# A change to a kernel

A Trainium2 kernel in raw Bass. Each change is traced through the code before it is run; then its result is given, and at the end why.

## The inputs

From the reference program:

~~~python
D_MODEL = 2048
BATCH = 1
SEQ = 256
DEPTH = 2
N_MIXERS = 2
PLE_DIM = 256
CONV_K = 31
FFN_CONV_K = 3
D_FF = 5632
DIFF_HEAD_DIM = 128
DIFF_HEADS = D_MODEL // (2 * DIFF_HEAD_DIM)
Q_BLOCK = 128
N_CONV_LAYERS = (DEPTH + 1) // 2
N_ATTN_LAYERS = DEPTH // 2
RMS_EPS = 1e-6
LN_EPS = 1e-5
MASK_VALUE = -1e30
kernel_name = "hybrid_conformer_conv_diff_attn_convffn"
_drawn_inputs = setup_inputs
def setup_inputs(seed: int = 0) -> dict:
    key = jax.random.key(seed)
    ks = jax.random.split(key, 32)
    D, F, dh = D_MODEL, D_FF, DIFF_HEAD_DIM
    na, nb = N_CONV_LAYERS, N_ATTN_LAYERS
    nrm = lambda k, shape, s: jax.random.normal(k, shape, jnp.float32) * s
    gain = lambda k, shape: 1.0 + 0.05 * jax.random.normal(k, shape, jnp.float32)
    return {
        "x": nrm(ks[0], (BATCH, SEQ, D), 1.0),
        "p": nrm(ks[1], (DEPTH, BATCH, SEQ, PLE_DIM), 1.0),
        "pre_mix_g": gain(ks[2], (DEPTH, D)),
        "post_mix_g": gain(ks[3], (DEPTH, D)),
        "conv_w_pw1": nrm(ks[4], (na, D, 2 * D), D ** -0.5),
        "conv_b_pw1": nrm(ks[5], (na, 2 * D), 0.02),
        "conv_w_dw": nrm(ks[6], (na, CONV_K, D), CONV_K ** -0.5),
        "conv_b_dw": nrm(ks[7], (na, D), 0.02),
        "conv_ln_g": gain(ks[8], (na, D)),
        "conv_ln_b": nrm(ks[9], (na, D), 0.02),
        "conv_w_pw2": nrm(ks[10], (na, D, D), D ** -0.5),
        "conv_b_pw2": nrm(ks[11], (na, D), 0.02),
        "attn_w_qkv": nrm(ks[12], (nb, D, 3 * D), D ** -0.5),
        "attn_lambda_q1": nrm(ks[13], (nb, dh), 0.1),
        "attn_lambda_k1": nrm(ks[14], (nb, dh), 0.1),
        "attn_lambda_q2": nrm(ks[15], (nb, dh), 0.1),
        "attn_lambda_k2": nrm(ks[16], (nb, dh), 0.1),
        "attn_subln_g": gain(ks[17], (nb, 2 * dh)),
        "attn_w_o": nrm(ks[18], (nb, D, D), D ** -0.5),
        "pre_ffn_g": gain(ks[19], (DEPTH, D)),
        "post_ffn_g": gain(ks[20], (DEPTH, D)),
        "ffn_w_in": nrm(ks[21], (DEPTH, D, 2 * F), D ** -0.5),
        "ffn_w_dw": nrm(ks[22], (DEPTH, FFN_CONV_K, 2 * F), FFN_CONV_K ** -0.5),
        "ffn_w_out": nrm(ks[23], (DEPTH, F, D), F ** -0.5),
        "ple_pre_g": gain(ks[24], (DEPTH, D)),
        "ple_w_gate": nrm(ks[25], (DEPTH, D, D), D ** -0.5),
        "ple_b_gate": nrm(ks[26], (DEPTH, D), 0.02),
        "ple_w_proj": nrm(ks[27], (DEPTH, PLE_DIM, D), PLE_DIM ** -0.5),
        "ple_post_g": gain(ks[28], (DEPTH, D)),
    }
def setup_inputs(seed=0):
    import zlib
    import numpy as np
    out = dict(_drawn_inputs(seed))
    spreads = {}
    factors = {'attn_lambda_q1': 64.0,
     'attn_lambda_k1': 54.752,
     'attn_subln_g': 2.691,
     'ple_pre_g': 4.48,
     'ple_b_gate': 24.143,
     'attn_lambda_q2': 6.281,
     'attn_lambda_k2': 6.853}
    for name, (base, spread) in spreads.items():
        noise = np.random.default_rng([zlib.crc32(name.encode()), seed]).standard_normal(out[name].shape)
        drawn = base * np.exp(spread * noise) if base else spread * noise
        out[name] = __import__('jax').numpy.asarray(drawn.astype(out[name].dtype))
    for name, factor in factors.items():
        out[name] = (out[name] * factor).astype(out[name].dtype)
    return out
~~~

## The kernel

This version passes the check below. Parts that the changes do not touch are left out, as marked.

~~~python
import math
from contextlib import ExitStack
import concourse.bass as bass
from concourse import mybir
F32 = mybir.dt.float32
F32R = mybir.dt.float32r
ALU = mybir.AluOpType
ACT = mybir.ActivationFunctionType
AX_X = mybir.AxisListType.X
P = 128
RING = 4
UNIT_KT = 2
UNIT_N = 512
PAIR_N = UNIT_N // 2
# ... lines 15 to 19 left out
        self.sem, self.n, self.loop = sem, 0, None
# ... lines 21 to 33 left out
def trunk(nc, t, out):
    D = t["x"].shape[2]
    T = t["x"].shape[1]
    FF = t["ffn_w_out"].shape[1]
    DEPTH = t["p"].shape[0]
    PLE = t["p"].shape[3]
    CK = t["conv_w_dw"].shape[1]
    FK = t["ffn_w_dw"].shape[1]
    DH = t["attn_lambda_q1"].shape[1]
    HEADS = D // (2 * DH)
    KT = D // P
    FT = FF // P
    HALVES = T // P
    NC = D // UNIT_N
    UPC = KT // UNIT_KT
    FUPC = FT // UNIT_KT
    PIECES = NC * HALVES
    assert (DH, HALVES, FK, PLE, UPC, FUPC, DEPTH) == (P, 2, 3, 2 * P, 8, 22, 2)
    LAMBDA_INIT = 0.8 - 0.6 * math.exp(-0.3 * 1)
    SCALE = DH ** -0.5
    CH_GLU, CH_FFN, CH_QK = D // PAIR_N, FF // PAIR_N, D // PAIR_N
    ACT_PAIRS = 5
    PE_TAPS = 14
    WARM_UP, MIX_WARM, TURN_WARM = 6, ((5, 4), (2, 5)), 4
    CLOSING = 3
    QUICK = {"mix0": 0, "ple0": 1, "mix1": 2}
# ... lines 60 to 65 stand in the diff
    place, UNITS = {}, 0
    for name, units in (("pw2", NC * UPC),
                        ("up0", CH_FFN * UPC), ("down0", NC * FUPC), ("proj0", NC - EARLY[0]), ("gate0", UPC), ("gates0", (NC - 1) * UPC),
                        ("early1", EARLY[1]), ("qk", CH_QK * UPC), ("v", NC * UPC), ("wo", NC * UPC),
                        ("up1", CH_FFN * UPC), ("down1", NC * FUPC), ("proj1", NC - EARLY[1]), ("gate1", UPC), ("gates1", (NC - 1) * UPC)):
        place[name] = UNITS
        UNITS += units
    made_before, chunks = {}, 0
    for name in place:
        stage = name.rstrip("01")
        if name == "pw2" or stage in ("down", "gate", "early", "proj", "gates", "v", "wo"):
            made_before[name] = chunks
            chunks += {"gate": 1, "gates": NC - 1, "early1": EARLY[1], "proj": NC - EARLY[1]}.get(name if name == "early1" else stage, NC)
    sets_before = {"up0": 0, "qk": CH_FFN, "up1": CH_FFN + CH_QK}
    ADD = {"mix0": 0, "ffn0": 1, "ple0": 2, "mix1": 3, "ffn1": 4, "ple1": 5}
    LEFT = {"ln": 0, "ffn0": 1, "ple0": 2, "mix1": 3, "attn": 4, "ffn1": 5, "ple1": 6}
    HNORM = {"mix0": 0, "ffn0": 1, "ple0": 2, "mix1": 3, "ffn1": 4, "ple1": 5}
    ON_PE = (0, 2, 1)
    ON_DVE = (4, 6, 3, 5, 7)
    BLOCKS, PV_LAG = HEADS * HALVES, 6
    STEPS = BLOCKS + 2
    V_START = 2
    BPC = BLOCKS // NC
    V_POS = [V_START + a * (NC * UPC - 2 - V_START) // (STEPS - 1) for a in range(STEPS)]
    V_NEW = [b - a for a, b in zip([0] + V_POS, V_POS)]
    V_COPY = {next(a for a in range(STEPS) if V_POS[a] >= UPC * (c + 1)): c for c in range(NC - 1)}
    arena = -(-nc.sbuf_base // 32) * 32
    SLOT = 4096
    top = [arena + 4 * FT * 2 * T]
# ... lines 95 to 103 left out
    raw = sb("raw", [P, RING, UNIT_KT, UNIT_N])
    w_hi = sb("w_hi", [P, RING, UNIT_KT, UNIT_N], F32R)
    w_lo = sb("w_lo", [P, RING, UNIT_KT, UNIT_N], F32R)
# ... lines 107 to 109 left out
    p_x = sb("p_x", [P, PLE // P, 2, T], F32R)
# ... lines 111 to 127 left out
    col_at, groups = {}, []
    def group(parts, of):
        start = sum(g[1] for g in groups if g[2] == of)
# ... lines 131 to 134 left out
        groups.append((parts, rows, of, start))
# ... lines 136 to 139 left out
            group([(f"ffn_tap{layer}{tap}", rows_of(t["ffn_w_dw"][layer, tap:tap + 1]))]
                  + [("ple_pre_g", rows_of(t["ple_pre_g"]))] * (layer == tap == 0), "cols")
    for tap in range(0, CK, P // KT):
        group([(f"conv_tap{tap}", rows_of(t["conv_w_dw"][0, tap:min(tap + P // KT, CK)]))], "conv")
    n_of = {of: sum(g[1] for g in groups if g[2] == of) for of in ("cols", "conv")}
    n_parts = sum(len(g[0]) for g in groups)
    cols = sb("cols", [P, n_of["cols"]])
    EXT, TILE4 = 4 * (T + FK - 1), 4 * T
    work = top[0]
    top[0] += 4 * (EXT + TILE4 + 4 * T) + 32
    def tenant(at, name, shape, dt=F32):
        assert at % 32 == 0
        return nc.alloc_sbuf_tensor_at(name, shape, dt, offset=at)
    ext = tenant(work, "ext", [P, 4, T + FK - 1])
    acc = tenant(work + 4 * EXT, "acc", [P, 4, T])
    sil = tenant(work + 4 * (EXT + TILE4), "sil", [P, 2, T])
    prod = tenant(work + 4 * (EXT + TILE4 + 2 * T), "prod", [P, 2, T])
    gain = tenant(work, "gain", [P, D])
    y_sink = tenant(work + 4 * D, "y_sink", [P, UNIT_N])
    mask = tenant(work + 4 * D + 4 * UNIT_N, "mask", [P, T])
    mid = tenant(arena, "mid", [P, FT, 2, T], F32R)
    hn = tenant(arena + 16 * SLOT, "hn", [P, HALVES, D])
    h_sink = tenant(arena + 20 * SLOT, "h_sink", [P, UNIT_N])
    PAD = CK - 1
    const_rows = tenant(arena + 14 * SLOT, "const_rows", [P, len(groups), P])
# ... lines 165 to 170 stand in the diff
    glu_gate = tenant(arena + 19 * SLOT, "glu_gate", [P, 2, T])
    nshift = tenant(arena + 19 * SLOT + SLOT // 2, "nshift", [P, T])
    inv_d = tenant(arena + 19 * SLOT + 3 * SLOT // 4, "inv_d", [P, P])
    inv_p = tenant(arena + 19 * SLOT + 7 * SLOT // 8, "inv_p", [P, P])
    acc2 = tenant(arena + 20 * SLOT + SLOT // 2, "acc2", [P, 2, 2, T])
    vq_sum = tenant(arena + 21 * SLOT + SLOT // 2, "vq_sum", [P, 2, T])
    y_kept = tenant(x_at + nbytes([P, KT, T]), "y_kept", [P, PIECES, UNIT_N])
    x32 = tenant(x_at, "x32", [P, KT, T])
    xn = tenant(x_at + nbytes([P, KT, T]), "xn", [P, KT, T])
    tap_diag = tenant(x_at, "tap_diag", [P, PE_TAPS, P])
    wg = tenant(raw_at, "wg", [P, GRING, UNIT_KT, UNIT_N])
    y_mix = tenant(arena, "y_mix", [P, PIECES, UNIT_N])
    z = tenant(arena, "z", [P, HALVES, D])
    p_32 = tenant(arena + 5 * SLOT - nbytes([P, PLE // P, T]), "p_32", [P, PLE // P, T])
    w_early = tenant(x_at + 4 * nbytes([P, 2, T]), "w_early", [P, EARLY[0], UNIT_KT, UNIT_N])
    z_early = tenant(arena + 16 * SLOT, "z_early", [P, HALVES, EARLY[1] * UNIT_N])
    sig = tenant(arena + 9 * SLOT, "sig", [P, HALVES, UNIT_N])
    bias = tenant(arena + 14 * SLOT, "bias", [P, D])
    qk = tenant(arena, "qk", [P, HEADS, 4, T])
    v_sb = tenant(arena + 8 * SLOT, "v_sb", [P, HALVES, D])
    w_t = tenant(arena + 12 * SLOT, "w_t", [P, HEADS, 3, P])
    lam_rows = tenant(arena + 12 * SLOT, "lam_rows", [P, 4, P])
    score = tenant(arena + 15 * SLOT, "score", [P, 2, 2, T])
    probs = tenant(arena + 21 * SLOT, "probs", [P, 2, T])
    wts = tenant(arena + 21 * SLOT + SLOT // 2, "wts", [P, 2, T])
# ... lines 196 to 199 left out
    with ctx:
        def sem(name):
            return ctx.enter_context(nc.semaphore(name))
        ps = ctx.enter_context(nc.psum_tensor("ps", [P, 8, UNIT_N], F32))
# ... lines 204 to 212 left out
        p_landed = sem("p_landed")
        gain_landed = sem("gain_landed")
        bias_landed = sem("bias_landed")
        lam_landed = sem("lam_landed")
        pool_consts = sem("pool_consts")
        pads_clear = sem("pads_clear")
        cols_turned = sem("cols_turned")
        cols_ready = sem("cols_ready")
        hstats_done = sem("hstats_done")
        var_ready = sem("var_ready")
        rstd_ready = sem("rstd_ready")
        hn_ready = sem("hn_ready")
        turned = sem("turned")
        x_hi = sem("x_hi")
        x_ready = sem("x_ready")
        rstd_all_ready = sem("rstd_all_ready")
        p_turned = sem("p_turned")
        p_hi = sem("p_hi")
        p_ready = sem("p_ready")
        stats_done = sem("stats_done")
        h_updated = sem("h_updated")
        low_copied = sem("low_copied")
        gates_ready = sem("gates_ready")
        glu_landed = [sem(f"glu_landed{s}") for s in range(GRING)]
# ... lines 237 to 242 stand in the diff
        glu_scaled = sem("glu_scaled")
        glu_done = sem("glu_done")
        diags_made = sem("diags_made")
        accs_begun = sem("accs_begun")
        products_made = sem("products_made")
        products_added = sem("products_added")
        v_done = sem("v_done")
        v_summed = sem("v_summed")
        shift_made = sem("shift_made")
        shift_ready = sem("shift_ready")
        v_shifted = sem("v_shifted")
        mean_made = sem("mean_made")
        silu_loaded = sem("silu_loaded")
        pe_taps = sem("pe_taps")
        moments = sem("moments")
        diag_ready = sem("diag_ready")
        spread = sem("spread")
        centered = sem("centered")
        squared = sem("squared")
        scaled = sem("scaled")
        silu_ln = sem("silu_ln")
        first_tap = sem("first_tap")
        taps_done = sem("taps_done")
        silu_done = sem("silu_done")
# ... lines 267 to 275 left out
        p_copied = sem("p_copied")
# ... lines 277 to 321 left out
        def wait_pair(engine, p):
            c, q = divmod(p, 2)
            if q:
                engine.wait_ge(glu_used, UPC * (c + 1))
            else:
                engine.wait_ge(first_half, c + 1)
        def glu_slot(u):
            return SLOT_OF[u % GRING]
        def consts_loader(n):
            parts = [len(g[0]) for g in groups[:2]]
# ... lines 332 to 334 left out
        def load_constants(engine, which):
            n = 0
            for g, (parts, _, _, _) in enumerate(groups):
# ... lines 338 to 345 left out
        def _(sp):
# ... lines 347 to 350 left out
            def token_stage(name, w, units, chunks_per_loop=1):
                wv = w.rearrange("(k p) n -> p k n", p=P)
                with sp.Fori(0, w.shape[1] // (UNIT_N * chunks_per_loop)) as i:
                    for n in range(chunks_per_loop * units):
# ... lines 355 to 357 left out
                        load(i, chunks_per_loop * units, u,
                             [(raw[:, u % RING, q], wv[:, UNIT_KT * j + q, columns]) for q in range(UNIT_KT)])
            def feature_stage(name, w, blocks, chunks):
                wv = w.rearrange("(k p) (b n) -> p k b n", p=P, b=blocks)
                with sp.Fori(0, chunks) as i:
                    for j in range(UPC):
                        u = place[name] + j
                        load(i, UPC, u,
                             [(raw[:, u % RING, :, PAIR_N * b:PAIR_N * (b + 1)],
                               wv[:, UNIT_KT * j:UNIT_KT * (j + 1), b, bass.ds(i * PAIR_N, PAIR_N)])
                              for b in range(2)])
            def projection(layer, name, chunks):
                wv = t["ple_w_proj"][layer].rearrange("(k p) n -> p k n", p=P)
                for c in chunks:
                    u = place[name] + c - chunks[0]
                    load(None, 0, u, [(raw[:, u % RING, q], wv[:, q, UNIT_N * c:UNIT_N * (c + 1)])
                                      for q in range(UNIT_KT)])
            def load_first(u, f):
                wv = t["conv_w_pw1"][0].rearrange("(k p) (b n) -> p k b n", p=P, b=2)
                for q in range(UNIT_KT):
                    sp.dma_start(wg[:, glu_slot(u), q].rearrange("p (b n) -> p b n", b=2)[:, :, P * f:P * (f + 1)],
                                 wv[:, UNIT_KT * u + q, :, P * f:P * (f + 1)]).then_inc(glu_landed[glu_slot(u)] if f else half_landed[u], 16)
            def load_glu(u):
                c, j = divmod(u, UPC)
                wv = t["conv_w_pw1"][0].rearrange("(k p) (b n) -> p k b n", p=P, b=2)
                if u >= GRING:
                    sp.wait_ge(glu_used, u - GRING + 1)
                for b in range(2):
                    sp.dma_start(wg[:, glu_slot(u), :, PAIR_N * b:PAIR_N * (b + 1)],
                                 wv[:, UNIT_KT * j:UNIT_KT * (j + 1), b, PAIR_N * c:PAIR_N * (c + 1)]).then_inc(glu_landed[glu_slot(u)], 16)
# ... lines 388 to 400 left out
            for u in range(UPC, CH_GLU * UPC):
                load_glu(u)
                if u == GRING + 2 * UPC:
                    sp.wait_ge(glu_used, 2 * UPC)
# ... lines 405 to 408 left out
            for u in range(UPC):
                if u < RING:
                    sp.wait_ge(glu_used, max(n for n in range(CH_GLU * UPC) if glu_slot(n) == u) + 1)
                load(None, 0, u, [(raw[:, u % RING, q], wv[:, UNIT_KT * u + q, 0:UNIT_N]) for q in range(UNIT_KT)])
            with sp.Fori(0, NC - 1) as i:
                for n in range(UPC):
                    u = UPC + n
                    load(i, UPC, u, [(raw[:, u % RING, q], wv[:, UNIT_KT * n + q, bass.ds(i * UNIT_N + UNIT_N, UNIT_N)])
                                     for q in range(UNIT_KT)])
            for layer in range(DEPTH):
# ... lines 419 to 427 left out
                for j in range(UPC):
                    u = place[f"gate{layer}"] + j
                    load(None, 0, u, [(raw[:, u % RING, q], wv[:, UNIT_KT * j + q, 0:UNIT_N]) for q in range(UNIT_KT)])
# ... lines 431 to 438 left out
        def _(pool):
            nc.gpsimd.memset(ident[:], 0.0).then_inc(pool_consts, 1)
            pool.wait_ge(pool_consts, 1)
            nc.gpsimd.affine_select(out=ident[:], in_=ident[:], compare_op=ALU.not_equal, fill=1.0, base=0,
                                    pattern=[[-1, P]], channel_multiplier=1).then_inc(pool_consts, 1)
            nc.gpsimd.memset(minus_half[:], -0.5).then_inc(pool_consts, 1)
            nc.gpsimd.memset(ones[:], 1.0).then_inc(pool_consts, 1)
            nc.gpsimd.memset(inv_p[:], -1.0 / P).then_inc(pool_consts, 1)
            nc.gpsimd.memset(inv_d[:], 1.0 / D).then_inc(pool_consts, 1)
            load_constants(pool, "second")
            pool.wait_ge(x_landed[1], 32)
            load_constants(pool, "pool")
            rows_of_p = lambda layer: t["p"][layer, 0].rearrange("(h p) n -> p h n", p=P)
            pool.dma_start(p_rows[:], rows_of_p(0)).then_inc(p_landed, 16)
            powers = [0]
            def power(dst, src, n):
                powers[0] += 1
                pool.wait_ge(var_ready, powers[0])
                nc.gpsimd.tensor_tensor(dst, src, minus_half[:, 0:n], ALU.pow).then_inc(rstd_ready, 1)
            def power_by_halves():
                for half in range(HALVES):
                    power(rstd[:, half:half + 1], meansq[:, half:half + 1], 1)
            def load_gain(src):
                pool.dma_start(gain[:], src.partition_broadcast(P)).then_inc(gain_landed, 16)
            def load_bias(src):
                pool.dma_start(bias[:], src.partition_broadcast(P)).then_inc(bias_landed, 16)
            pool.wait_ge(pool_consts, 6)
            power(rstd[:], meansq[:], HALVES)
            pool.wait_ge(glu_used, UPC)
            load_gain(t["post_mix_g"][0])
            pool.wait_ge(cols_turned, len(groups))
            load_bias(t["conv_b_pw2"][0])
            power(rstd[:], meansq[:], HALVES)
            pool.wait_ge(early_ready, EARLY[0])
            pool.dma_start(z_saved[0][:], z_early[:]).then_inc(early_stored, 16)
            power_by_halves()
            for layer in range(DEPTH):
                if layer == 1:
                    pool.wait_ge(early_ready, EARLY[0] + EARLY[1])
                    pool.dma_start(z_saved[1][:], z_early[:]).then_inc(early_stored, 16)
                    power(rstd[:], meansq[:], HALVES)
                    for k, n in enumerate(("q1", "k1", "q2", "k2")):
                        pool.dma_start(lam_rows[:, k], t[f"attn_lambda_{n}"][0].partition_broadcast(P)).then_inc(lam_landed, 16)
                    pool.wait_ge(set_free, sets_before["qk"] + 2 + 3)
                    load_gain(t["post_mix_g"][1])
                    nc.gpsimd.memset(mask[:], 0.0).then_inc(pool_consts, 1)
                    pool.wait_ge(pool_consts, 7)
                    nc.gpsimd.affine_select(out=mask[:, P:T], in_=mask[:, P:T], compare_op=ALU.is_ge, fill=MASK, base=0,
                                            pattern=[[-1, P]], channel_multiplier=1).then_inc(pool_consts, 1)
                    for c in range(NC):
                        mine = slice(HALVES * c, HALVES * (c + 1))
                        power(orstd[:, mine].rearrange("p a b -> p (a b)"), omean[:, mine].rearrange("p a b -> p (a b)"), BPC)
                    power_by_halves()
                power(rstd[:], meansq[:], HALVES)
                if layer == 0:
                    pool.wait_ge(p_turned, 1)
                    pool.dma_start(p_rows[:], rows_of_p(1)).then_inc(p_landed, 16)
                pool.wait_ge(mid_ready, CH_FFN * (layer + 1) + 1)
# ... lines 497 to 507 left out
        def _(act):
            act.sem_inc(stats_done, 1)
            act.sem_inc(hstats_done, 1)
            def split(i, per, first, n):
                for u in range(first, first + n):
                    act.wait_ge(landed[u % RING], plus(i, 32 * per // RING, 32 * (u // RING + 1)))
                    act.wait_ge(units_used, plus(i, per, slot_free(u)))
                    nc.scalar.copy(w_hi[:, u % RING], raw[:, u % RING]).then_inc(hi_split, 1)
# ... lines 516 to 576 left out
            def keep_rstd(n, bank=6):
                act.wait_ge(spread, n)
                nc.scalar.copy(rstd_all[:], ps[:, bank, 0:T]).then_inc(rstd_all_ready, 1)
            def keep_columns(some):
                for g in some:
                    _, rows, of, first = groups[g]
                    act.wait_ge(cols_turned, g + 1 if g < 2 else len(groups))
                    dst = {"cols": cols, "conv": wconv}[of]
                    bank, at = column_bank(g)
                    nc.scalar.copy(dst[:, first:first + rows], ps[:, bank, at:at + rows]).then_inc(cols_ready, 1)
# ... lines 587 to 591 left out
            keep_columns(range(2, len(groups)))
            act.wait_ge(p_turned, 1)
            nc.scalar.copy(p_32[:], ps[:, 4].rearrange("p (k t) -> p k t", t=T)).then_inc(p_copied, 1)
            act.wait_ge(cols_ready, len(groups))
# ... lines 596 to 603 left out
                    source = glu[:, 2 + q]
                nc.scalar.activation(glu_gate[:, q], source, ACT.Sigmoid, bias=col("conv_b_pw1", KT + p)).then_inc(gates_ready, 1)
            def square(p):
                if p < 2:
                    act.wait_ge(v_shifted, 1)
                else:
                    act.wait_ge(v_done, p + 1)
                nc.scalar.activation(vq[:, p, 1], vq[:, p, 0], ACT.Square).then_inc(squared, 1)
            def first_taps(p):
                act.wait_ge(glu_done, p + 1)
                if p >= 2:
                    act.wait_ge(v_done, p - 1)
                for n in range(2 * ACT_PAIRS):
                    k, a = divmod(n, 2)
                    if n == 1 and p >= 2:
                        continue
                    if p and k and a == 0:
                        act.wait_ge(products_added, (ACT_PAIRS - 1) * (p - 1) + (k - 1 or ACT_PAIRS - 1))
                    ins = nc.scalar.activation(acc2[:, p % 2, a] if k == 0 else products[:, k - 1, a], u_ext[:, p, n:n + T],
                                               ACT.Identity if n == 0 else ACT.Copy, scale=wconv[:, n * KT + p:n * KT + p + 1],
                                               bias=col("conv_b_dw", p) if n == 0 else 0.0)
                    if k and a == 1:
                        ins.then_inc(products_made, 1)
                        if p == PAIRS - 1 and k == 2:
# ... lines 628 to 635 stand in the diff
                    square(1)
# ... lines 637 to 645 stand in the diff
                if 3 <= p < PAIRS - 1:
                    square(p - 1)
                if p == PAIRS - 3:
                    act.wait_ge(glu_used, CH_GLU * UPC - 2 * UPC + 6)
                    split(None, 0, 0, 1)
            square(PAIRS - 1)
# ... lines 652 to 657 stand in the diff
                    nc.scalar.activation(vq[:, kt, 0], vq[:, kt, 0], ACT.Silu, bias=col("conv_ln_b", kt),
                                         scale=col("conv_ln_g", kt)).then_inc(silu_ln, 1)
                act.wait_ge(silu_ln, 2 * g + 2)
                if g == 2:
                    act.wait_ge(early_made, 1)
                nc.scalar.copy(x[:, 2 * g:2 * g + 2, 0], vq[:, 2 * g:2 * g + 2, 0]).then_inc(x_hi, 2)
                if g in (3, 5):
                    split(None, 0, RING + g // 2 - 1, 1)
            def token_stage(name, add, biases=False, done=0, table=lambda: None):
                def post(i, c):
                    end = place[name] + UPC * (c + 1 if i is None else 1 + peeled)
                    def made(half):
                        if biases:
                            act.wait_ge(biased, c * HALVES + (half + 1))
                        else:
                            wait_chunk(act, name, c, half, plus(i, UPC, used(end)))
                    y_squares(c * HALVES + PIECES * ADD[add], lambda half: ps[:, c * HALVES + half], c, made)
                peeled = int(done > 0)
                if done:
                    chunk(None, 0, place[name], lambda: post(None, 0), done=done)
                with act.Fori(0, NC - 1 - peeled) as i:
                    chunk(i, UPC, place[name] + UPC * peeled, lambda: post(i, i + 1 if peeled else i))
                first = place[name] + UPC * (NC - 1)
                split(None, 0, first + RING, RING + 1)
                table()
# ... lines 683 to 686 left out
            for c in range(EARLY[0]):
                b = 5 - 2 * c
                nc.scalar.copy(z_early[:, :, UNIT_N * c:UNIT_N * (c + 1)], ps[:, b:b + 2]).then_inc(early_ready, 1)
            token_stage("pw2", "mix0", biases=True, done=4)
            for layer in range(DEPTH):
                if layer == 1:
                    for c in range(EARLY[1]):
                        for half in range(HALVES):
                            wait_chunk(act, "early1", c, half, used(place["early1"] + c + 1))
                            ins = nc.scalar.copy(z_early[:, half, UNIT_N * c:UNIT_N * (c + 1)], ps[:, 2 * c + half])
                        ins.then_inc(early_ready, 1)
                    new_h_quick("ple0", "mix1", lambda kt: col("pre_mix_g", KT + kt), place["qk"], 2)
                    def qk_chunk(i, c, s, last):
# ... lines 700 to 707 left out
                        nc.scalar.copy(qk[:, c], ps[:, 4 * s:4 * s + 4, T:2 * T]).then_inc(low_copied, 1)
# ... lines 709 to 728 left out
                    def copy_weights(b):
                        act.wait_ge(wts_turned, b + 1)
                        blocks = slice(0, 1) if b % 2 == 0 else slice(1, 3)
                        nc.scalar.copy(w_t[:, b // 2, blocks],
# ... lines 733 to 771 left out
                def up_chunk(i, c, s):
# ... lines 773 to 783 left out
                    nc.scalar.copy(ext[:, :, FK - 1:], ps[:, 4 * s:4 * s + 4, T:2 * T]).then_inc(low_copied, 1)
# ... lines 785 to 795 left out
                    nc.scalar.copy(mid[:, bass.ds(c * 2, 2), 0], prod[:]).then_inc(mid_hi, 1)
# ... lines 797 to 821 left out
                def project(c):
                    act.wait_ge(units_used, used(place[f"proj{layer}"] + c - EARLY[layer] + 1))
                    b = 2 * (c % 2)
                    nc.scalar.copy(z[:, :, UNIT_N * c:UNIT_N * (c + 1)], ps[:, b:b + 2]).then_inc(proj_ready, 1)
# ... lines 826 to 828 left out
                if layer == 0:
                    act.wait_ge(p_turned, 2)
                    nc.scalar.copy(p_x[:, :, 0], tiles[:, 14:16]).then_inc(p_hi, 1)
# ... lines 832 to 853 left out
                else:
# ... lines 855 to 858 left out
                    for k, n in enumerate(ON_PE):
                        _, half, columns = piece(n)
                        act.wait_ge(sums_made, k + 1)
                        nc.scalar.copy(h[:, half, columns], ps[:, k]).then_inc(sums_kept, 1)
# ... lines 863 to 866 left out
        def _(dve):
# ... lines 868 to 872 left out
            def split(i, per, first, n):
                for u in range(first, first + n):
                    dve.wait_ge(hi_split, plus(i, per, u + 1))
                    dve.wait_ge(units_used, plus(i, per, slot_free(u)))
                    nc.vector.tensor_tensor(w_lo[:, u % RING], raw[:, u % RING], w_hi[:, u % RING].bitcast(F32),
                                            ALU.subtract).then_inc(split_done, 1)
# ... lines 879 to 890 left out
            def x_low(left, scale, kts=range(KT)):
                for kt in kts:
# ... lines 893 to 896 left out
                    nc.vector.scalar_tensor_tensor(x[:, kt, 1], tiles[:, turned_at(left, kt)], scale(kt), x[:, kt, 0].bitcast(F32),
                                                   ALU.mult, ALU.subtract).then_inc(x_ready, 1)
# ... lines 899 to 1010 left out
            for g in range(KT // 2):
                two = slice(2 * g, 2 * g + 2)
                nc.vector.tensor_tensor(xn[:, two], x32[:, two], rstd_tiles[:, 0:2], ALU.mult).then_inc(xn_ready, 2)
            dve.wait_ge(cols_ready, len(groups))
# ... lines 1015 to 1030 left out
            def convolve(p, taps):
# ... lines 1032 to 1036 left out
                for n, tap in enumerate(taps):
# ... lines 1038 to 1042 left out
                                                             nshift[:] if tap == 1 else both[:, a], ALU.mult, ALU.add))
                    made[a] = step.value()
                    if p == PAIRS - 2 and n == len(taps) // 2:
                        add_up(p - 1)
                    k = (n + 1) // each
                    if (n + 1) % each == 0 and 1 <= k < ACT_PAIRS - 1:
                        dve.wait_ge(products_made, (ACT_PAIRS - 1) * p + k + 1)
                        if k > 1:
                            dve.wait_ge(products_added, (ACT_PAIRS - 1) * p + k - 1)
                        nc.vector.tensor_tensor(sums, sums, products[:, k], ALU.add).then_inc(products_added, 1)
                dve.wait_ge(dve_step, step.value())
                dve.wait_ge(products_added, (ACT_PAIRS - 1) * p + ACT_PAIRS - 2)
            def join(p):
                both = acc2[:, p % 2]
                nc.vector.tensor_tensor(both, both, products[:, 0], ALU.add).then_inc(products_added, 1)
                dve.wait_ge(products_added, (ACT_PAIRS - 1) * (p + 1))
                if p == PAIRS - 1:
                    dve.wait_ge(pe_taps, 1)
                    step.mark(nc.vector.tensor_tensor(both[:, 0], ps[:, 6, 0:T], both[:, 0], ALU.add))
                    dve.wait_ge(dve_step, step.value())
                nc.vector.tensor_tensor(vq[:, p, 0], both[:, 0], both[:, 1], ALU.add).then_inc(v_done, 1)
            for p in range(PAIRS):
                if p == 1:
                    unscaled(1)
# ... lines 1067 to 1072 stand in the diff
                    nc.vector.tensor_tensor(vq[:, 0:2, 0], vq[:, 0:2, 0], nshift[:].unsqueeze(1).to_broadcast([P, 2, T]),
                                            ALU.add).then_inc(v_shifted, 1)
                if 3 <= p < PAIRS - 1:
                    add_up(p - 2)
                taps = list(range(2 * ACT_PAIRS, CK - (PE_TAPS if p == PAIRS - 1 else 0)))
                convolve(p, taps if p < 2 else taps[0:1] + [1] + taps[1:])
                if p == PAIRS - 3:
                    split(None, 0, 0, 1)
            join(PAIRS - 1)
            mean = ps[:, 2, 0:T].unsqueeze(1).to_broadcast([P, 2, T])
            scale = ps[:, 7, 0:T].unsqueeze(1).to_broadcast([P, 2, T])
            def center(groups_of_two):
                for g in groups_of_two:
                    part = vq[:, 2 * g:2 * g + 2, 0]
                    nc.vector.tensor_tensor(part, part, mean, ALU.subtract).then_inc(centered, 1)
            def scale_up(g):
                dve.wait_ge(centered, g + 1)
                part = vq[:, 2 * g:2 * g + 2, 0]
                nc.vector.tensor_tensor(part, part, scale, ALU.mult).then_inc(scaled, 1)
            def low_of(g):
                tiles_of = slice(2 * g, 2 * g + 2)
                dve.wait_ge(x_hi, KT * LEFT["ln"] + 2 * (g + 1))
                nc.vector.tensor_tensor(x[:, tiles_of, 1], vq[:, tiles_of, 0], x[:, tiles_of, 0].bitcast(F32),
                                        ALU.subtract).then_inc(x_ready, 2)
# ... lines 1097 to 1104 left out
            nc.vector.scalar_tensor_tensor(meansq[:], ps[:, 3:5, 0:1].rearrange("p a b -> p (a b)"), LN_EPS, ssum[:],
                                           ALU.add, ALU.subtract).then_inc(var_ready, 1)
# ... lines 1107 to 1135 left out
            dve.wait_ge(p_hi, 1)
            nc.vector.tensor_tensor(p_x[:, :, 1], p_32[:], p_x[:, :, 0].bitcast(F32), ALU.subtract).then_inc(p_ready, 1)
# ... lines 1138 to 1176 left out
            for layer in range(DEPTH):
                if layer == 1:
# ... lines 1179 to 1211 left out
                    step.mark(nc.vector.tensor_tensor(lam[:, 4:5], lam[:, 3:4], lam[:, 2:3], ALU.subtract))
# ... lines 1213 to 1291 left out
                def up_chunk(i, c, s):
# ... lines 1293 to 1320 left out
                    nc.vector.tensor_tensor(mid[:, bass.ds(c * 2, 2), 1], prod[:], mid[:, bass.ds(c * 2, 2), 0].bitcast(F32),
                                            ALU.subtract).then_inc(mid_ready, 1)
# ... lines 1323 to 1346 left out
                if layer == 0:
                    dve.wait_ge(p_hi, 2)
                    nc.vector.tensor_tensor(p_x[:, :, 1], tiles[:, 14:16], p_x[:, :, 0].bitcast(F32),
                                            ALU.subtract).then_inc(p_ready, 1)
# ... lines 1351 to 1422 left out
        def _(pe):
            pe.sem_inc(units_used, RING)
            mm = nc.tensor.matmul
# ... lines 1426 to 1465 left out
            def spread_statistic(bank, n):
                pe.wait_ge(diag_ready, 2 * n)
                for half in range(HALVES):
                    ins = mm(ps[:, bank, P * half:P * (half + 1)], ones[:], diag[:, half], start=True, stop=True)
                ins.then_inc(spread, 1)
            def feature_chunk(i, per, name, s, c, left, n, between=None):
                def product(j):
                    u = place[name] + n * UPC + j
                    pe.wait_ge(split_done, plus(i, per, is_split(u)))
                    for q in range(UNIT_KT):
                        kt = UNIT_KT * j + q
                        for f in range(4):
                            columns = slice(P * f, P * (f + 1))
                            mm(ps[:, 4 * s + f], w_hi[:, u % RING, q, columns], x[:, kt].rearrange("p a t -> p (a t)"),
                               start=kt == 0, stop=False)
                            ins = mm(ps[:, 4 * s + f, 0:T], w_lo[:, u % RING, q, columns], x[:, kt, 0],
# ... lines 1482 to 1496 left out
            def half_unit(u, bank, kts, operand, start, stop, half):
                for q, kt in enumerate(kts):
                    hi, lo = (operand[:, kt, a, P * half:P * (half + 1)] for a in range(2))
                    first, last = start and q == 0, stop and q == UNIT_KT - 1
                    mm(bank(half), hi, w_hi[:, u % RING, q], start=first, stop=False)
                    mm(bank(half), hi, w_lo[:, u % RING, q], start=False, stop=False)
                    ins = mm(bank(half), lo, w_hi[:, u % RING, q], start=False, stop=last)
# ... lines 1504 to 1528 left out
            def turn_columns(some):
                for g in some:
                    _, rows, _, _ = groups[g]
                    bank, at = column_bank(g)
                    ins = nc.tensor.transpose(ps[:, bank, at:at + rows], const_rows[0:rows, g], ident[0:rows, 0:rows])
                    ins.then_inc(cols_turned, 1)
            def turn_x(c):
                pe.wait_ge(x_landed[c], 32)
                if c >= 2:
                    pe.wait_ge(x32_ready, 4 * (c - 1))
                for kt in range(4 * c, 4 * c + 4):
                    for half in range(HALVES):
                        ins = nc.tensor.transpose(tiles[:, KT // 2 + kt % (KT // 2), P * half:P * (half + 1)],
                                                  h[:, half, P * kt:P * (kt + 1)], ident[:])
                    if kt % 2 == 1:
                        ins.then_inc(x_turned, 1)
            def glu_unit(c, j, blocks, source):
                u = UPC * c + j
                if c == 0 and 0 in blocks:
                    pe.wait_ge(half_landed[u], 32)
                else:
                    pe.wait_ge(glu_landed[glu_slot(u)], 32 * (u // GRING + 1))
                for q in range(UNIT_KT):
                    kt = UNIT_KT * j + q
                    for f in blocks:
# ... lines 1554 to 1559 stand in the diff
            pe.wait_ge(pool_consts, 2)
            keep_warm(WARM_UP, 2)
            pe.wait_ge(consts_landed["first"], 16 * len(groups[0][0]))
            turn_columns(range(1))
            turn_x(0)
            for j in range(UPC):
                pe.wait_ge(x32_ready, UNIT_KT * (j + 1))
                ins = glu_unit(0, j, (0, 2), x32)
                if j in (0, 2, 4):
                    turn_x(j // 2 + 1)
                if j == 3:
                    pe.wait_ge(consts_landed["second"], 16 * len(groups[1][0]))
                    turn_columns(range(1, 2))
            ins.then_inc(first_half, 1)
            pe.wait_ge(cols_ready, 2)
            for j in range(UPC):
                glu_unit(0, j, (1, 3), x32).then_inc(glu_used, 1)
                if j == 0:
                    pe.wait_ge(pool_consts, 6)
                    spread_statistic(4, 1)
                if j == 1:
                    pe.wait_ge(consts_landed["pool"], 16 * (n_parts - len(groups[0][0]) - len(groups[1][0])))
                    turn_columns(range(2, len(groups)))
                    pe.wait_ge(rstd_all_ready, 1)
                    pe.wait_ge(p_landed, 16)
                    for k in range(PLE // P):
                        for half in range(HALVES):
                            turned_p = nc.tensor.transpose(tiles[:, 8 + k, P * half:P * (half + 1)],
                                                           p_rows[:, half, P * k:P * (k + 1)], ident[:])
                    turned_p.then_inc(p_turned, 1)
            pe.wait_ge(rstd_all_ready, 1)
            pe.wait_ge(cols_ready, len(groups))
            pe.wait_ge(p_copied, 1)
            for c in range(1, CH_GLU):
                for q in range(2):
                    if c == 2:
                        pe.wait_ge(shift_ready, 1)
                    if c >= 2:
                        pe.wait_ge(glu_done, 2 * (c - 2) + q + 1)
# ... lines 1599 to 1605 stand in the diff
                            mm(ps[:, 0, 0:T], inv_p[:], vq[:, 0, 0], start=True, stop=True).then_inc(shift_made, 1)
                        if q == 1:
                            ins.then_inc(glu_used, 1)
                    if q == 0:
                        ins.then_inc(first_half, 1)
            def token_means(pair, banks, k):
                for a, bank in banks:
                    for half in range(HALVES):
                        ins = mm(ps[:, bank + half, 0:1], pair[:, a, P * half:P * (half + 1)], inv_d[:, 0:1],
                                 start=k == 0, stop=k == PAIRS - SUMMED)
                return ins
            def mean_of(pair, k):
                return mm(ps[:, 2, 0:T], inv_d[:], pair[:, 0], start=k == 0, stop=k == PAIRS - SUMMED)
            def stats_of(p):
                k = p - SUMMED + 1
                pe.wait_ge(v_done, p + 1)
                ins = mean_of(vq[:, p], k)
                if p == PAIRS - 1:
                    ins.then_inc(mean_made, 1)
                token_means(vq[:, p], ((0, 0),), k)
                pe.wait_ge(squared, p + 1)
                return token_means(vq[:, p], ((1, 3),), k)
            pe.wait_ge(glu_done, PAIRS - 1)
            pe.wait_ge(v_summed, SUMMED - 1)
            mean_of(vq_sum, 0)
            token_means(vq_sum, ((0, 0), (1, 3)), 0)
            pe.wait_ge(glu_done, PAIRS)
            pe.wait_ge(diags_made, PE_TAPS)
            for n in range(PE_TAPS):
                if n == PE_TAPS - 3:
                    stats_of(PAIRS - 2)
                ins = mm(ps[:, 6, 0:T], tap_diag[:, n], u_ext[:, PAIRS - 1, CK - PE_TAPS + n:CK - PE_TAPS + n + T],
                         start=n == 0, stop=n == PE_TAPS - 1)
            ins.then_inc(pe_taps, 1)
            stats_of(PAIRS - 1).then_inc(moments, 1)
            def project_early(c, half):
                for k in range(PLE // P):
                    ins = mm(ps[:, 5 - 2 * c + half], p_32[:, k, P * half:P * (half + 1)], w_early[:, c, k],
# ... lines 1644 to 1656 left out
            for layer in range(DEPTH):
                if layer == 1:
                    for c in range(EARLY[1]):
# ... lines 1660 to 1662 left out
                        token_unit(u, lambda half: ps[:, 2 * c + half], (0, 1), p_x, True, True)
# ... lines 1664 to 1682 left out
                    def weighted_sum(b, bank):
                        head = b // 2
                        for k in range(b % 2 + 1):
                            ins = mm(ps[:, bank, 0:2 * DH], w_t[:, head, b % 2 + k], v_sb[:, k, 2 * DH * head:2 * DH * (head + 1)],
# ... lines 1687 to 1689 left out
                    for a in range(STEPS):
# ... lines 1691 to 1693 left out
                        if a < BLOCKS:
# ... lines 1695 to 1697 left out
                            for m in range(2):
                                ins = mm(ps[:, 4 + a % 2, T * m:T * m + P * (b + 1)], qk[:, head, m, P * b:P * (b + 1)],
# ... lines 1700 to 1756 left out
                def project(c, between=lambda: None):
# ... lines 1758 to 1760 left out
                    token_unit(u, lambda half: ps[:, 2 * (c % 2) + half], (0, 1), p_x, True, True, between)
# ... lines 1762 to 1783 left out
            for k, n in enumerate(ON_PE):
                _, half, columns = piece(n)
                mm(ps[:, k], ident[:], h[:, half, columns], start=True, stop=False)
                pe.wait_ge(diag_ready, 11 + half)
                mm(ps[:, k], diag[:, half], z[:, half, columns], start=False, stop=True).then_inc(sums_made, 1)
# ... lines 1789 to 1806 left out
~~~

## The check

Each version is built for the chip and then run in the instruction-level simulator with its race detector on. The run must end, and the outputs must be finite and agree with the reference within bounds. A version can fail by a data race, a semaphore race, a deadlock, NaN or inf, wrong values, a read of memory that it has not written, or a refusal by the build. The simulator fills memory that was never written with NaN and refuses most reads of bytes that still belong to an earlier tile.

## Change 1, to the kernel above

~~~diff
--- before.py
+++ after.py
@@ -60,6 +60,7 @@
     ALONE = ("ffn0", "mix1", "ffn1")
     GRING = 12
     PAIRS = 2 * CH_GLU
+    SPLIT_J = UPC - 1
     SUMMED = PAIRS - 2
     SLOT_OF = (6, 10, 7, 11, 0, 4, 8, 1, 2, 3, 5, 9)
     EARLY = (2, 2)
@@ -165,6 +166,7 @@
     u_ext = tenant(arena, "u_ext", [P, KT, PAD + T])
     vq = tenant(arena + 5 * SLOT, "vq", [P, KT, 2, T])
     wconv = tenant(arena + 13 * SLOT, "wconv", [P, n_of["conv"]])
+    g_split = tenant(arena + 14 * SLOT, "g_split", [P, 2, UNIT_KT, UNIT_N], F32R)
     diag = tenant(arena + 13 * SLOT + SLOT // 2, "diag", [P, 2, P])
     products = tenant(arena + 16 * SLOT, "products", [P, ACT_PAIRS - 1, 2, T])
     glu = tenant(arena + 18 * SLOT, "glu", [P, 4, T])
@@ -237,6 +239,10 @@
         half_landed = [sem(f"half_landed{u}") for u in range(UPC)]
         glu_used = sem("glu_used")
         first_half = sem("first_half")
+        glu_hi = sem("glu_hi")
+        glu_split = sem("glu_split")
+        last_x_hi = sem("last_x_hi")
+        last_x_ready = sem("last_x_ready")
         x_turned = sem("x_turned")
         x32_ready = sem("x32_ready")
         xn_ready = sem("xn_ready")
@@ -628,8 +634,18 @@
                             square(p - 1)
                     if k == 0 and a == (p < 2):
                         ins.then_inc(accs_begun, 1)
+            def glu_high(c):
+                u = UPC * c + SPLIT_J
+                act.wait_ge(glu_landed[glu_slot(u)], 32 * (u // GRING + 1))
+                act.wait_ge(glu_used, UPC * c)
+                nc.scalar.copy(g_split[:, 0], wg[:, glu_slot(u)]).then_inc(glu_hi, 1)
             for p in range(PAIRS):
                 gate_of(p)
+                if p == 0:
+                    act.wait_ge(xn_ready, KT)
+                    nc.scalar.copy(p_x[:, :, 0], xn[:, UNIT_KT * SPLIT_J:]).then_inc(last_x_hi, 1)
+                if p % 2 and p < PAIRS - 1:
+                    glu_high((p + 1) // 2)
                 first_taps(p)
                 if p == 2:
                     square(0)
@@ -637,9 +653,6 @@
                     for n in range(PE_TAPS):
                         nc.scalar.activation(tap_diag[:, n], ident[:], ACT.Copy,
                                              scale=wconv[:, (CK - PE_TAPS + n) * KT + PAIRS - 1:(CK - PE_TAPS + n) * KT + PAIRS]).then_inc(diags_made, 1)
-                if p == 9:
-                    act.wait_ge(p_copied, 1)
-                    nc.scalar.copy(p_x[:, :, 0], p_32[:]).then_inc(p_hi, 1)
                 if p == 1:
                     act.wait_ge(shift_made, 1)
                     nc.scalar.copy(nshift[:], ps[:, 0, 0:T]).then_inc(shift_ready, 1)
@@ -652,6 +665,8 @@
             nc.scalar.activation(h_sink[:, 0:1], glu_gate[:, 0, 0:1], ACT.Silu).then_inc(silu_loaded, 1)
             act.wait_ge(glu_used, CH_GLU * UPC)
             split(None, 0, 1, RING - 1)
+            act.wait_ge(p_copied, 1)
+            nc.scalar.copy(p_x[:, :, 0], p_32[:]).then_inc(p_hi, 1)
             for g in range(KT // 2):
                 act.wait_ge(scaled, g + 1)
                 for kt in range(2 * g, 2 * g + 2):
@@ -1067,6 +1082,15 @@
                 gated(p)
                 if p:
                     join(p - 1)
+                if p == 0:
+                    dve.wait_ge(last_x_hi, 1)
+                    dve.wait_ge(xn_ready, KT)
+                    nc.vector.tensor_tensor(p_x[:, :, 1], xn[:, UNIT_KT * SPLIT_J:], p_x[:, :, 0].bitcast(F32),
+                                            ALU.subtract).then_inc(last_x_ready, 1)
+                if p % 2 and p < PAIRS - 1:
+                    dve.wait_ge(glu_hi, (p + 1) // 2)
+                    nc.vector.tensor_tensor(g_split[:, 1], wg[:, glu_slot(UPC * (p + 1) // 2 + SPLIT_J)], g_split[:, 0].bitcast(F32),
+                                            ALU.subtract).then_inc(glu_split, 1)
                 if p == 2:
                     dve.wait_ge(shift_ready, 1)
                     dve.wait_ge(v_done, 2)
@@ -1554,6 +1578,15 @@
                         ins = mm(ps[:, 4 * (c % 2) + f, 0:T], wg[:, glu_slot(u), q, P * f:P * (f + 1)], source[:, kt],
                                  start=kt == 0, stop=kt == KT - 1)
                 return ins
+            def glu_split_unit(c, blocks):
+                pe.wait_ge(last_x_ready, 1)
+                pe.wait_ge(glu_split, c)
+                for q in range(UNIT_KT):
+                    for f in blocks:
+                        for w_part, x_part in ((0, 0), (0, 1), (1, 0)):
+                            ins = mm(ps[:, 4 * (c % 2) + f, 0:T], g_split[:, w_part, q, P * f:P * (f + 1)], p_x[:, q, x_part],
+                                     start=False, stop=q == UNIT_KT - 1 and w_part == 1)
+                return ins
             def keep_warm(n, bank):
                 for _ in range(n):
                     mm(ps[:, bank, 0:P], ident[:], ident[:], start=True, stop=True)
@@ -1599,7 +1632,7 @@
                     for j in range(UPC):
                         if c == 1 and q == 0:
                             pe.wait_ge(xn_ready, UNIT_KT * (j + 1))
-                        ins = glu_unit(c, j, (q, 2 + q), xn)
+                        ins = glu_unit(c, j, (q, 2 + q), xn) if j != SPLIT_J else glu_split_unit(c, (q, 2 + q))
                         if c == 1 and q == 0 and j == 4:
                             pe.wait_ge(glu_done, 2)
                             pe.wait_ge(v_done, 1)
~~~

### Trace

1. The hunks in diff order:
   - `SPLIT_J = UPC - 1` = 7.
   - New SBUF tenant `g_split` at `arena + 14 * SLOT`, shape [P, 2, 2, 512] F32R.
   - Four semaphores: `glu_hi`, `glu_split`, `last_x_hi`, `last_x_ready`.
   - ScalarE: `glu_high(c)` copies `wg[:, glu_slot(u)]` to `g_split[:, 0]`. At p == 0 a copy of `xn[:, 14:]` goes to `p_x[:, :, 0]`.
   - ScalarE: the `p_32` to `p_x` copy moves from p == 9 to after the `glu_used` wait and a split.
   - VectorE: the low parts go to `p_x[:, :, 1]` and `g_split[:, 1]`.
   - TensorE: `glu_split_unit`, banks `4 * (c % 2) + f`, replaces unit j = 7 for c >= 1.

2. Sizes and indices. KT = 16, UPC = 8, CH_GLU = 2048 / 256 = 8, PAIRS = 16. `xn[:, 14:]` is [P, 2, T], matching `p_x[:, :, 0]`. One `wg` slot is [P, 2, 512], matching `g_split[:, 0]`. The units concerned are u = 15, 23, ..., 63, and `UPC * (p + 1) // 2 + 7` at p = 1, 3, 13 gives 15, 23, 63, the same as ScalarE's `UPC * c + 7`. The indices agree.

3. Can the new waits form a circle? At p = 0, ScalarE waits for `xn_ready` 16, and VectorE makes all eight increments of 2 before its p loop. VectorE then waits for `last_x_hi` 1, which needs `gate_of(0)` and that copy only. At p = 1, ScalarE waits for landed unit 15 and `glu_used` 8, which TensorE reaches at the end of c = 0. The load of unit 15 waits for `glu_used` 4. VectorE runs `join(0)`, which depends on pair 0, before it waits for `glu_hi` 1, so TensorE's `v_done` 1 at c = 1, j = 4 is supplied before its j = 7 needs `glu_split` 1. No circle here.

4. A middle and a last trip. At p = 3, `glu_high(2)` needs `glu_used` 16; that is the end of c = 1, which TensorE reaches without anything from p = 3. Unit 23 loads after `glu_used` 12. TensorE at c = 2, q = 0, j = 7 then needs `glu_split` 2 from VectorE's p = 3, which follows gate 3 and `join(2)`. At p = 13, `glu_high(7)` needs `glu_used` 56. At p = 15 the condition `p < PAIRS - 1` skips it. Seven increments match c = 1..7.

5. Is `g_split` rewritten while TensorE reads it? `glu_high(c)` waits for `glu_used` 8c, whose last increment hangs on the final matmul of chunk c - 1. The Trainium skill's TensorE page states that matmuls complete in program order, so both blocks of the old chunk have been read. VectorE's write follows `glu_hi`, which follows the same wait. Its read of part 0 also follows `glu_hi`. The reuse across chunks is ordered.

6. Does a `wg` slot get reloaded before the split readers finish? The next load in that slot waits for `glu_used, u - GRING + 1`. For a split unit that increment follows matmuls gated by `glu_split`, hence both the copy and the subtraction. Closed by `pe.wait_ge(glu_split, c)`.

7. Arithmetic and operands. For each q the three products are high·high, high·low and low·high. `start=False` continues the group opened at kt = 0, and stop falls at q = 1 with `w_part == 1`, the last product. Operands are F32R in SBUF with 128 columns, outputs 256 fp32 in one bank. The sum is the same as that of the fp32 unit to the split's precision.

8. `p_x` borrowed for activations. TensorE's first borrowed read is gated by `last_x_ready` 1. The later write of `p_32`'s high part follows `act.wait_ge(glu_used, CH_GLU * UPC)` = 64, so all split matmuls are over. VectorE's low write follows `p_hi` 1. The p == 9 copy that would have destroyed the borrowed data is gone, and its `p_copied` wait moved with it. Ordered.

9. Who else owns `arena + 14 * SLOT`? `g_split` takes 2·2·512·4 = 8192 bytes, SLOT 14 up to 16. `products` starts at 16, and `wconv` (31·16·4 = 1984 bytes) and `diag` end inside slot 13. `const_rows` starts at 14. Its last transposes, `turn_columns(range(2, ...))`, are issued at c = 0, j = 1 of the second half, before the matmul that raises `glu_used` to 8. That old tenant is finished when `glu_high(1)` writes.

10. Another tenant there is `bias = tenant(arena + 14 * SLOT, "bias", [P, D])`, 2048·4 = 8192 bytes: exactly the same bytes. When is it written? The pool runs `pool.wait_ge(glu_used, UPC)`, `load_gain`, `pool.wait_ge(cols_turned, len(groups))`, then `load_bias(t["conv_b_pw2"][0])`. Both waits are satisfied at the end of chunk 0, so the DMA is issued as chunk 1 begins. The diff leaves this place untouched.

11. Does anything order that DMA against `g_split`? `glu_high(1)` waits for landed unit 15 and `glu_used` 8; neither says anything about `bias_landed`. VectorE's write waits for `glu_hi`, TensorE's reads for `glu_split`. On the other side, the pool waits for no `glu_hi` or `glu_split`. So a DMA write of SLOT 14..16 and ScalarE's and VectorE's writes plus TensorE's reads of the same bytes start from the same event, `glu_used` = 8, with no edge between them. The printed waits offer no escape.

12. Whatever the order, the values are also lost: if the bias lands first, chunks 1..7 overwrite it, and pw2 with `biases=True` later needs it from those bytes. If it lands in the middle, a GLU chunk multiplies bias values. Both are finite and wrong, but come after the unordered accesses.

13. Forecast: the semaphore counts, chunk reuse and `p_x` loan hold. The new tenant sits on `bias` while the pool's early bias DMA is in flight, unordered on every schedule, so the race detector should report a data race first; on a chip wrong values would be the likely consequence.

Verdict before the run: it fails with a data race (chance of passing: 3 in 100).

### Result

The version failed with a data race.

~~~text
RaceCondition: Single-core race (core 0)
WRITE(g_split_89) without proper synchronization with prior op WRITE(bias_110) that updates bias_landed to 16, but this WRITE only waited on bias_landed >= 0. The prior op is SDMA packets on SWDGE queue 0 (qPoolDynamic) engines 0,1,2,3,4,5,6,7,8,9,10,11,12,13,14,15 (#19 on engine 0).
Prior Instruction I-2548 :  PL DMACopy wait:S[cols_turned]>=12 out=[dt.float32@bias_110_set:[[2048, 128], [1, 2048]]] in=[dt.float32@in_conv_b_pw2_set:[[0, 128], [1, 2048]]] queue=qPoolDynamic mode=Copy oob_is_err=True cce_op=AluOpType.bypass single_packet=False ant_dge_precooked=False  update:S[bias_landed]+=16
Current Instruction I-2698 : ACT TensorCopy wait:S[glu_used]>=8 out=[dt.float32r@g_split_89_set:[[2048, 128], [1, 1024]]] in=[dt.float32@wg_103_set+11264:[[12288, 128], [1, 1024]]]  update:S[glu_hi]++1
~~~

## Trying a fix

Step 11 found it: I-2548 writes `bias` behind `cols_turned` 12, and I-2698 writes `g_split` behind `glu_used` 8 but sees `bias_landed` at 0. The load must follow the last GLU chunk; delaying it also cures step 12's lost bias, which making ScalarE wait would not.

~~~diff
--- before.py
+++ after.py
@@ -474,4 +474,5 @@
             load_gain(t["post_mix_g"][0])
             pool.wait_ge(cols_turned, len(groups))
+            pool.wait_ge(glu_used, CH_GLU * UPC)
             load_bias(t["conv_b_pw2"][0])
             power(rstd[:], meansq[:], HALVES)
~~~

`glu_used` reaches 64 on the last split matmul, after `glu_split` 7 and so after every ScalarE and VectorE access of `g_split`. The pool's next power needs the LayerNorm variance, made after the GLU, so the delay closes no visible circle. The remaining risk is a left-out tenant or an early left-out wait on `bias_landed`; the `p_x` loan and the chunk reuse look ordered. Chance of passing: 87 in 100.

The patched version passed the check.

The pass confirms that waiting for `glu_used` 64 removes the race and that the delayed load closes no circle; the patched version was not run on a chip. The patch cures the fault. It gives up the overlap of the bias load with GLU chunks 1 to 7 and no part of the change. The retained wait on `cols_turned` now adds no order, since the 64th increment follows those transposes.

## Why change 1 failed

The rule that decides it is from the Trainium skill's DMA page: a DMA's data has landed only once its full semaphore increment has arrived. So an access by another engine is ordered after the DMA's write by a wait that follows that increment, directly or through another count, and before it if the issuing engine waits for that access; here neither wait stood, nor a drain or a barrier.

In the kernel before the change these lines were safe: after the column transposes, nothing printed used those bytes until the bias.

A chip would be harmed unless the DMA happened to land after the last `g_split` read: either the bias is overwritten before pw2 or a GLU chunk multiplies bias values (not run).

The trace in hindsight. The forecast was right. Step 12's "Whatever the order" is too wide: a bias that landed after the last `g_split` read would spoil nothing, and one that landed between chunks would be lost without a GLU chunk multiplying it. Steps 10 and 11 decided it, and both hold. The consequence in step 12, the lost or mixed values, is absent from the patched version, since the load there follows the last `g_split` read. Its pass agrees with steps 3 to 8 in the simulator: the semaphore counts, chunk reuse and loan of `p_x`. Step 9's `const_rows` also holds: `cols_turned` reaches 12 before `glu_used` reaches 8.

To carry over. When a new buffer is placed over bytes with other tenants, list every tenant of those bytes; check when an earlier one is last used and, for a later one, when its first write, such as an early load, is issued, not only when its data is used.
